# A change to a kernel

A Trainium2 kernel in Tile. Each change is traced through the code before it is run; then its result is given, and at the end why.

## The inputs

From the reference program:

~~~python
D_MODEL = 2048
BATCH = 1
SEQ = 256
DEPTH = 2
CHUNK = 64
Q_BLOCK = 128
D_MIX = D_MODEL
D_ATT = D_MIX // 2
D_SSM = D_MIX - D_ATT
N_HEADS = 8
HEAD_DV = D_ATT // N_HEADS
HEAD_DK = HEAD_DV // 2
SSM_GROUP = 16
N_GROUPS = D_SSM // SSM_GROUP
STATE = 64
N_BUCKETS = 32
MAX_DISTANCE = 128
EPS = 1e-6
NEG_INF = -1e30
D_IN = 4 * D_ATT + 2 * D_SSM
kernel_name = "hybrid_diffattn_s5_parallel_heads"
_drawn_inputs = setup_inputs
def setup_inputs(seed: int = 0) -> dict:
    key = jax.random.key(seed)
    ks = jax.random.split(key, 20)
    f32 = jnp.float32
    nrm = lambda k, shape, s: jax.random.normal(k, shape, f32) * s
    x = jax.random.normal(ks[0], (BATCH, SEQ, D_MODEL), f32)
    rel_bias = nrm(ks[1], (N_BUCKETS, N_HEADS), 0.1)
    pre_norm_g = 1.0 + nrm(ks[2], (DEPTH, D_MODEL), 0.02)
    post_norm_g = 1.0 + nrm(ks[3], (DEPTH, D_MODEL), 0.02)
    w_in = nrm(ks[4], (DEPTH, D_MODEL, D_IN), D_MODEL ** -0.5)
    lambda_q1 = nrm(ks[5], (DEPTH, HEAD_DK), 0.1)
    lambda_k1 = nrm(ks[6], (DEPTH, HEAD_DK), 0.1)
    lambda_q2 = nrm(ks[7], (DEPTH, HEAD_DK), 0.1)
    lambda_k2 = nrm(ks[8], (DEPTH, HEAD_DK), 0.1)
    subln_g = 1.0 + nrm(ks[9], (DEPTH, HEAD_DV), 0.02)
    ssm_a_re = -0.5 + nrm(ks[10], (DEPTH, N_GROUPS, STATE), 0.01)
    ssm_a_im = (math.pi * jnp.arange(STATE, dtype=f32))[None, None, :] + nrm(ks[11], (DEPTH, N_GROUPS, STATE), 0.01)
    ssm_log_dt = jax.random.uniform(ks[12], (DEPTH, N_GROUPS), f32, math.log(1e-3), math.log(1e-1))
    ssm_b_re = nrm(ks[13], (DEPTH, N_GROUPS, STATE, SSM_GROUP), (2 * SSM_GROUP) ** -0.5)
    ssm_b_im = nrm(ks[14], (DEPTH, N_GROUPS, STATE, SSM_GROUP), (2 * SSM_GROUP) ** -0.5)
    ssm_c_re = nrm(ks[15], (DEPTH, N_GROUPS, SSM_GROUP, STATE), (2 * STATE) ** -0.5)
    ssm_c_im = nrm(ks[16], (DEPTH, N_GROUPS, SSM_GROUP, STATE), (2 * STATE) ** -0.5)
    ssm_d = nrm(ks[17], (DEPTH, D_SSM), 1.0)
    w_glu = nrm(ks[18], (DEPTH, D_SSM, 2 * D_SSM), D_SSM ** -0.5)
    w_out = nrm(ks[19], (DEPTH, D_MIX, D_MODEL), D_MIX ** -0.5)
    return {"x": x, "rel_bias": rel_bias, "pre_norm_g": pre_norm_g, "post_norm_g": post_norm_g,
            "w_in": w_in, "lambda_q1": lambda_q1, "lambda_k1": lambda_k1,
            "lambda_q2": lambda_q2, "lambda_k2": lambda_k2, "subln_g": subln_g,
            "ssm_a_re": ssm_a_re, "ssm_a_im": ssm_a_im, "ssm_log_dt": ssm_log_dt,
            "ssm_b_re": ssm_b_re, "ssm_b_im": ssm_b_im, "ssm_c_re": ssm_c_re,
            "ssm_c_im": ssm_c_im, "ssm_d": ssm_d, "w_glu": w_glu, "w_out": w_out}
def setup_inputs(seed=0):
    import zlib
    import numpy as np
    out = dict(_drawn_inputs(seed))
    spreads = {}
    factors = {'subln_g': 2.802,
     'ssm_a_re': 8.0,
     'ssm_b_re': 3.039,
     'ssm_b_im': 3.097,
     'ssm_c_re': 3.063,
     'ssm_c_im': 3.01}
    for name, (base, spread) in spreads.items():
        noise = np.random.default_rng([zlib.crc32(name.encode()), seed]).standard_normal(out[name].shape)
        drawn = base * np.exp(spread * noise) if base else spread * noise
        out[name] = __import__('jax').numpy.asarray(drawn.astype(out[name].dtype))
    for name, factor in factors.items():
        out[name] = (out[name] * factor).astype(out[name].dtype)
    return out
~~~

## The kernel

This version passes the check below. Parts that the changes do not touch are left out, as marked.

~~~python
import math
from collections import deque
from contextlib import ExitStack
import concourse.bass as bass
import concourse.tile as tile
from concourse import mybir
from concourse._compat import with_exitstack
from concourse.masks import make_identity
F32 = mybir.dt.float32
F32R = mybir.dt.float32r
I32 = mybir.dt.int32
AF = mybir.ActivationFunctionType
ALU = mybir.AluOpType
AX = mybir.AxisListType
DEPTH = 2
D = 2048
HEADS = 8
NPAIR = 32
EPS = 1e-6
NK = 3.0 / 16.0
DK = math.sqrt(D)
NEG = -1e30
MAGIC = 12582912.0
SC = 70
Y0 = (80, 77)
W1 = 1
W2 = 3
TB = 38
PG = 1
CAP = 1500.0
RES = 0.0
SA = 51
SD = 2
SB = (75, 65)
SE = (2, 2)
PB = (80, 79)
PD = (1, 1)
F0 = 7
EB = 400
W3 = 4
WB = 1
LT = 6
LB = 2
SX = 144
NA = 2
TPS = ([(0, 1024), (1024, 1024)], [(0, 512), (512, 768), (1280, 768)])
WY = 2
UB = 1500
YS = (3, 3)
GELU_C = math.sqrt(2.0 / math.pi)
BUCKET_STARTS = [0, 1, 2, 3, 4, 5, 6, 7, 8, 12, 16, 23, 32, 46, 64, 91]
COL = {"q": 0, "k": 1024, "v": 2048, "za": 3072, "u": 4096, "zs": 5120}
@with_exitstack
def hybrid_trunk(ctx: ExitStack, tc, x, rel_bias, pre_norm_g, post_norm_g, w_in, lambda_q1, lambda_k1,
# ... lines 55 to 57 left out
    V, A, P, G, SY = nc.vector, nc.scalar, nc.tensor, nc.gpsimd, nc.sync
    cp = ctx.enter_context(tc.tile_pool(name="cp", bufs=1))
    rp = ctx.enter_context(tc.tile_pool(name="rp", bufs=1))
    wp = ctx.enter_context(tc.tile_pool(name="wp", bufs=5))
    sp = ctx.enter_context(tc.tile_pool(name="sp", bufs=3))
    tp = ctx.enter_context(tc.tile_pool(name="tp", bufs=3))
    t5 = ctx.enter_context(tc.tile_pool(name="t5", bufs=2))
    ty = ctx.enter_context(tc.tile_pool(name="ty", bufs=1))
    scp = ctx.enter_context(tc.tile_pool(name="sc", bufs=1))
    st = ctx.enter_context(tc.tile_pool(name="st", bufs=2))
    pa = ctx.enter_context(tc.tile_pool(name="pa", bufs=4, space=bass.MemoryType.PSUM))
    pb = ctx.enter_context(tc.tile_pool(name="pb", bufs=4, space=bass.MemoryType.PSUM))
    dp = ctx.enter_context(tc.tile_pool(name="dp", bufs=1, space=bass.MemoryType.DRAM))
    def R(i, name, dt=F32):
        return rp.tile([128, 2048], dt, tag=f"r{i}", name=name)
    def side(name):
        return pb.tile([128, 512], F32, tag="side", name=name)
    def acc(name):
        return pa.tile([128, 512], F32, tag="acc", name=name)
    def tmp(name):
        return tp.tile([128, 256], F32, tag="tmp", name=name)
    def tmp5(name):
        return t5.tile([128, 512], F32, tag="tmp5", name=name)
    load = [0.0]
    pload = [0.0]
    def tpose(o, i, idn):
        P.transpose(o, i, idn)
        pload[0] += 0.85 * i.shape[0]
    def cost(o):
        n = 1
        for d in o.shape[1:]:
            n *= d
        load[0] += 68 + n / 0.96
        return 68 + n / 0.96
    def mm4(o, l, r, start, stop):
        n, m = r.shape[-1], l.shape[-1]
        pload[0] += max(4 * n, 512) / 2.4 / (128 // max(m, 32)) * (1.0 if m > 64 else 1.7)
        mm(o, l, r, start, stop)
    def mm(o, l, r, start, stop):
        P.matmul(o, lhsT=l, rhs=r, start=start, stop=stop, skip_group_check=True)
    def tt(o, a, b, op):
        V.tensor_tensor(o, a, b, op=op)
        return cost(o)
    def mul(o, a, b):
        return tt(o, a, b, ALU.mult)
    def stt(o, a, s, b, op0, op1):
        V.scalar_tensor_tensor(out=o, in0=a, scalar=s, in1=b, op0=op0, op1=op1)
        return cost(o)
    def ts(o, a, s1, s2, op0, op1=None):
        if op1 is None:
            V.tensor_scalar(o, a, s1, None, op0=op0)
        else:
            V.tensor_scalar(o, a, s1, s2, op0=op0, op1=op1)
        return cost(o)
    def act(o, i, f, **kw):
        A.activation(out=o, in_=i, func=f, **kw)
    ident = cp.tile([128, 128], F32, name="ident")
    ones = cp.tile([128, 128], F32, name="ones")
    eye16 = cp.tile([128, 16], F32, name="eye16")
    bias = cp.tile([128, HEADS, 256], F32, name="bias")
    prm = cp.tile([128, 50], F32, name="prm")
    apow = cp.tile([128, 2, 64, 4], F32, name="apow")
    a4s = cp.tile([128, 2, 64], F32, name="a4s")
    cf = cp.tile([128, 2, 64], F32, name="cf")
    nlam = cp.tile([128, 2], F32, name="nlam")
    rbc = cp.tile([128, 256], F32, name="rbc")
    rst = cp.tile([128, 2, 2], F32, name="rst")
    ssx = cp.tile([128, 2, 5], F32, name="ssx")
    sso = cp.tile([128, 2, 5], F32, name="sso")
    t0t = cp.tile([128, 8, 64], F32, name="t0t")
    kt = cp.tile([128, 4, 2, 64], F32, name="kt")
    tabs = dp.tile([128, 3072], F32, name="tabs")
    tab = dp.tile([8, 384], F32, name="tab")
    uds = dp.tile([128, 2048], F32, name="uds")
    xsave = dp.tile([256, D], F32, name="xsave")
# ... lines 133 to 148 left out
    NCH = len(chunks)
    LAYER = NCH // DEPTH
    raw = {}
    split = {}
    def emit_dma(hs):
        if hs >= 2 * NCH:
            return
        l, seg, b = chunks[hs // 2]
        h = hs % 2
        t = wp.tile([128, 1024], F32, tag="raw", name="raw")
        raw[hs] = t
        if seg in ("u", "q", "k"):
            c0 = COL[seg] + 128 * b
            src = w_in_v[l][:, 8 * h:8 * h + 8, c0:c0 + 128]
        elif seg == "glu":
            k0, c0 = 4 * (b % 2) + 2 * h, 1024 * (1 - b // 2 % 2) + 512 * (b // 4)
            src = w_glu_v[l][:, k0:k0 + 2, c0:c0 + 512]
        elif seg == "U4":
            src = w_in_v[l][:, 4 * b + 2 * h:4 * b + 2 * h + 2, COL["u"]:COL["u"] + 512]
        elif seg == "out":
            k0, c0 = 4 * (b % 4) + 2 * h, 512 * (b // 4)
            src = w_out_v[l][:, k0:k0 + 2, c0:c0 + 512]
        else:
            k0, c0 = 4 * (b % 4) + 2 * h, COL[seg] + 512 * (b // 4)
            src = w_in_v[l][:, k0:k0 + 2, c0:c0 + 512]
        tv = t.rearrange("p (k c) -> p k c", k=src.shape[1])
        if hs == 0:
            for kk in range(2):
                SY.dma_start(out=tv[:, kk], in_=src[:, kk])
        else:
            SY.dma_start(out=tv, in_=src)
    weave = deque()
    late = {}
    urgent = deque()
    def fill(budget, force=False):
        while (budget > 0 and weave) or (urgent and (force or budget > 0)):
            if urgent:
                try:
                    budget -= next(urgent[0])
                except StopIteration:
                    urgent.popleft()
            if not weave or budget <= 0:
                continue
            try:
                budget -= next(weave[0])
            except StopIteration:
                weave.popleft()
    def emit_hi(hs, halves=False):
        if hs >= 2 * NCH:
            return
        if hs >= 2 * NCH - LT:
            hold = R((2, 3, 4, 5, 6, 8)[hs - 2 * NCH + LT], "hold", F32R)
            hi = hold[:, 0:1024]
            late[hs] = hold[:, 1024:2048]
        elif hs == 2 * LAYER - LB:
            hold = rp.tile([128, 2048], F32R, tag="U", name="hold")
            hi = hold[:, 0:1024]
            late[hs] = hold[:, 1024:2048]
        else:
            hi = sp.tile([128, 1024], F32R, tag="hi", name="hi")
        for p in range(1 + halves):
            c = slice(512 * p, 512 * p + 512) if halves else slice(0, 1024)
            act(hi[:, c], raw[hs][:, c], AF.Copy)
        split[hs] = (hi, None)
    def emit_lo(hs, budget, halves=False):
        if hs >= 2 * NCH:
            return
        src, hi = raw.pop(hs), split[hs][0]
        lo = late[hs] if hs in late else sp.tile([128, 1024], F32R, tag="lo", name="lo")
        hf = hi.bitcast(F32)
        if (weave and budget > 0) or urgent:
            budget = UB if urgent else budget
            fill(budget / 3)
            for p in range(2):
                c = slice(512 * p, 512 * p + 512)
                tt(lo[:, c], src[:, c], hf[:, c], ALU.subtract)
                fill(budget / 3)
        elif halves:
            for p in range(2):
                c = slice(512 * p, 512 * p + 512)
                tt(lo[:, c], src[:, c], hf[:, c], ALU.subtract)
        else:
            tt(lo, src, hf, ALU.subtract)
        split[hs] = (hi, lo)
    def newton_ops(o, v, n, i=0):
        y = st.tile([128, n], F32, tag=f"nwy{n}{i}", name="nwy")
        h = st.tile([128, n], F32, tag=f"nwh{n}{i}", name="nwh")
        yield ts(y.bitcast(I32), v.bitcast(I32), -0.5, float(0x5F380000), ALU.mult, ALU.add)
        yield mul(h, y, y)
        yield mul(h, h, v)
        yield stt(h, h, -10.0 / 3.0, h, ALU.add, ALU.mult)
        yield ts(v, v, 9.0 / 64.0, None, ALU.mult)
        yield stt(y, h, 5.0, y, ALU.add, ALU.mult)
        yield mul(h, y, y)
        yield mul(h, h, v)
        yield stt(o, h, -3.0, y, ALU.add, ALU.mult)
    def newton(o, v, n):
        for _ in newton_ops(o, v, n):
            pass
    S = {}
    gens = []
    starts = {}
    def at(hs, g):
        starts.setdefault(hs, []).append(g)
    waiting = {}
    def advance(g):
        waiting.pop(g, None)
        try:
            r = next(g)
            if r:
                waiting[g] = r
        except StopIteration:
            gens.remove(g)
    def run_first(hs):
        gens.extend(starts.pop(hs, []))
        for g in list(gens):
            if g not in waiting:
                advance(g)
    def run_second():
        room = 4
        again = True
        while again:
            again = False
            for g in list(gens):
                if waiting.get(g, 9) <= room:
                    room -= waiting[g]
                    advance(g)
                    again = True
    def until(key):
        while key not in S:
            yield
    def load_params():
        pt = R(7, "pt")
        SY.dma_start(out=pt[0:32, 0:128], in_=pre_norm_g.rearrange("l (k p) -> (l k) p", p=128))
        bt = R(8, "bt0")
        G.dma_start(out=pt[0:64, 128:256], in_=ssm_a_re.rearrange("l (m g) p -> (l m) (g p)", g=2))
        G.dma_start(out=pt[64:128, 128:256], in_=ssm_a_im.rearrange("l (m g) p -> (l m) (g p)", g=2))
        G.dma_start(out=pt[0:64, 256:258], in_=ssm_log_dt.rearrange("l (m g) -> (l m) g", g=2))
        G.dma_start(out=bt[0:32, 0:384], in_=onehot)
        G.dma_start(out=bt[0:32, 384:392], in_=rel_bias)
        G.dma_start(out=bt[0:16, 1408:1536], in_=ssm_d.rearrange("l (k p) -> (l k) p", p=128))
        G.dma_start(out=bt[16:18, 1408:1536], in_=subln_g)
        for i, v in enumerate((lambda_q1, lambda_k1, lambda_q2, lambda_k2)):
            G.dma_start(out=bt[0:2, 512 + 64 * i:576 + 64 * i], in_=v)
        S["pt"], S["bt0"] = pt, bt
    def params_gen():
        pt, bt = S["pt"], S["bt0"]
        V.tensor_copy(pt[0:64, 384:512].rearrange("p (g q) -> p g q", g=2),
                      pt[0:64, 256:258].unsqueeze(2).to_broadcast([64, 2, 64]))
        V.tensor_reduce(out=eye16, in_=ident.rearrange("p (a c) -> p c a", a=8), axis=AX.X, op=ALU.add)
        yield
        yield 2
        ps = side("psp")
        tpose(ps[:, 0:128], pt[:, 128:256], ident)
        tpose(ps[:, 128:192], pt[0:64, 384:512], ident[0:64, 0:64])
        mm4(ps[0:8, 192:512], bt[0:32, 384:392], bt[0:32, 0:320], True, True)
        ps2 = side("psp2")
        mm4(ps2[0:8, 0:64], bt[0:32, 384:392], bt[0:32, 320:384], True, True)
        tpose(ps2[:, 64:82], bt[0:18, 1408:1536], ident[0:18, 0:18])
        w = pt[:, 512:].rearrange("p (a c) -> p a c", c=64)
        names = {}
        def T(nm):
            names.setdefault(nm, len(names))
            return w[:, names[nm]]
        act(T("ar"), ps[:, 0:64], AF.Copy)
        act(T("ai"), ps[:, 64:128], AF.Copy)
        act(T("ld"), ps[:, 128:192], AF.Copy)
        act(bt[0:8, 1024:1344], ps[0:8, 192:512], AF.Copy)
        act(bt[0:8, 1344:1408], ps2[0:8, 0:64], AF.Copy)
        act(prm[:, 32:50], ps2[:, 64:82], AF.Copy)
        weave.append(params_ops(T, bt))
        SY.dma_start(out=tab, in_=bt[0:8, 1024:1408])
        yield from until("lam")
        yield 1
        psl = side("psl")
        mm4(psl[:, 0:2], ones[0:2], bt[0:2, 1796:1798], True, True)
        for l in range(2):
            ts(nlam[:, l:l + 1], psl[:, l:l + 1], -(0.8 - 0.6 * math.exp(-0.3 * l)), None, ALU.add)
        S["params"] = True
        while cur[0] < TB:
            yield
        SY.dma_start(out=tabs, in_=tab.rearrange("h r -> (h r)").unsqueeze(0).to_broadcast([128, 3072]))
        for _ in range(8):
            yield
        SY.dma_start(out=bias, in_=bass.AP(tensor=tabs.tensor, offset=tabs.offset + 127,
                                          ap=[[3071, 128], [384, 8], [1, 256]]))
        G.memset(bias[0:64, :, 192:256], NEG)
    def both(*gs):
        gs = list(gs)
        while gs:
            for g in list(gs):
                try:
                    yield next(g)
                except StopIteration:
                    gs.remove(g)
# ... lines 344 to 385 left out
        pr = [apow[:, 0, :, e] for e in range(4)]
# ... lines 387 to 389 left out
        def cf_ops():
            yield ts(T("nr"), pr[0], 1.0, None, ALU.subtract)
            yield mul(T("den"), T("ar"), T("ar"))
            yield mul(T("d2"), T("ai"), T("ai"))
            yield tt(T("den"), T("den"), T("d2"), ALU.add)
            V.reciprocal(out=T("den"), in_=T("den"))
            yield cost(T("den"))
            for o, p, q, op in ((0, T("nr"), pi[0], ALU.add), (1, pi[0], T("nr"), ALU.subtract)):
                yield mul(T("d2"), p, T("ar"))
                yield mul(T("d3"), q, T("ai"))
                yield tt(T("d2"), T("d2"), T("d3"), op)
                yield mul(cf[:, o], T("d2"), T("den"))
        def pow_ops():
            for e, s, o in ((1, 0, 0), (2, 1, 0), (3, 1, 1)):
                yield mul(T("p2"), pr[s], pr[o])
                yield mul(T("p3"), pi[s], pi[o])
                yield tt(pr[e], T("p2"), T("p3"), ALU.subtract)
                yield mul(T("p2"), pr[s], pi[o])
                yield mul(T("p3"), pi[s], pr[o])
                yield tt(pi[e], T("p2"), T("p3"), ALU.add)
# ... lines 410 to 414 left out
        lv = bt[0:2, 512:768].rearrange("p (a b d) -> p a b d", a=2, b=2)
        yield mul(lm, lv[:, :, 0], lv[:, :, 1])
        le = bt[0:2, 1792:1794]
        V.tensor_reduce(out=le, in_=lm, axis=AX.X, op=ALU.add)
# ... lines 419 to 423 left out
    def prep_gen(l, slots):
        K = f"{l}"
# ... lines 426 to 431 left out
        for a, src in enumerate((ssm_b_re, ssm_b_im)):
            SY.dma_start(out=bv[:, a], in_=src[l].rearrange("(m g) p c -> (g p) m c", g=2))
        cd = cn.rearrange("p (a b d q) -> p a b d q", a=2, b=8, d=2)
        for a, src in enumerate((ssm_c_re, ssm_c_im)):
            for d in range(2):
                SY.dma_start(out=cd[:, a, :, d], in_=src[l].rearrange("(b g) c p -> (g c) b p", g=8))
        for _ in range(4 if l else 6):
# ... lines 439 to 458 left out
        if l == 0:
            zb = rp.tile([128, 4096], F32, tag="big", name="zb")
# ... lines 461 to 542 left out
    def g_ops(l, ccv, tcn, gslots):
        while f"cmfree{l}" not in S:
            yield 100
        apl = [apow[:, a, 32 * l:32 * l + 32, :] for a in range(2)]
        gs = []
        for hf in range(2):
            gc = R(gslots[hf], "gc")
            gv = gc.rearrange("p (m a e c) -> p m a e c", m=16, a=2, e=4)
            ms = slice(16 * hf, 16 * hf + 16)
            cc = [ccv[:, a, ms].unsqueeze(2).to_broadcast([128, 16, 4, 16]) for a in range(2)]
            ap = [apl[a][:, ms].unsqueeze(3).to_broadcast([128, 16, 4, 16]) for a in range(2)]
# ... lines 554 to 563 left out
    def build(l, m):
        xt = S["xt"]
        pss = [side("psx")]
        pss.append(side("psx") if m == 0 else pss[0])
        for t in range(2):
            for i in range(2):
                k = 2 * m + i
                tpose(pss[i][:, 256 * i + 128 * t:256 * i + 128 * t + 128], xt[t][:, 128 * k:128 * k + 128], ident)
        for i in range(2):
            k = 2 * m + i
            act(S["hthi"][:, k], pss[i][:, 256 * i:256 * i + 256], AF.Copy, scale=pre_g[l][:, k:k + 1])
        for i in range(2):
            k = 2 * m + i
            stt(S["htlo"][:, k], pss[i][:, 256 * i:256 * i + 256], pre_g[l][:, k:k + 1],
                S["hthi"].bitcast(F32)[:, k], ALU.mult, ALU.subtract)
    def rstd_gen(l):
        xt = S["xt"]
        for n in range(4):
            for t in range(2):
                j = tmp5("junk")
                act(j, xt[t][:, 512 * n:512 * n + 512], AF.Square, accum_out=ssx[:, t, n:n + 1])
            yield
        dg = tmp("dg")
        def ops():
            v = st.tile([128, 2], F32, tag="nv", name="nv")
            V.tensor_reduce(out=v, in_=ssx, axis=AX.X, op=ALU.add)
            yield 70
            yield from newton_ops(rst[:, 0], v, 2)
            yield ts(rst[:, 1], rst[:, 0], -0.5 * NK * DK, None, ALU.mult)
            yield ts(rst[:, 0], rst[:, 0], -NK * DK, None, ALU.mult)
            for t in range(2):
                yield ts(dg[:, 128 * t:128 * t + 128], ident, rst[:, 0, t:t + 1], None, ALU.mult)
            S[f"rst{l}"] = True
        urgent.append(ops())
# ... lines 598 to 600 left out
        mm4(ps[:, 0:256], ones, dg, True, True)
        act(rbc, ps[:, 0:256], AF.Copy)
        S[f"rbc{l}"] = True
        yield
    def u_store(b0):
        cut = lambda t: t.rearrange("p (m b c) -> p m (b c)", m=4, b=8)[:, :, 64 * b0:64 * b0 + 256]
        SY.dma_start(out=cut(uds), in_=cut(S["u"]))
    def u_load(b0):
        src = uds.rearrange("(q g n) (m r) -> g m n q r", q=4, g=2, m=4)
        dst = S["U"].rearrange("p (q b) c -> p q (b c)", q=4)
        c = slice(64 * b0, 64 * b0 + 256)
        for g in range(2):
            for m in range(4):
                r = 64 * g + 16 * m
                SY.dma_start(out=dst[r:r + 16, :, c], in_=src[g, m, :, :, c])
    def toep_gen(l):
        S["t0"] = R(0, "t0").rearrange("p (j k i q c) -> p j k i q c", j=4, k=2, i=4, q=4)
# ... lines 618 to 635 left out
    def s_gen(l):
        yield from until(f"wi{l}")
        H = rp.tile([128, 2, NPAIR, 64], F32, tag="big", name="H")
        S["H"] = H
        G.memset(H[:, :, :, 0:1], 0.0)
        U = S["U"]
# ... lines 642 to 660 left out
    def scan_ops(l):
        H = S["H"]
        ar = apow[:, 0, 32 * l:32 * l + 32, 3].unsqueeze(1).to_broadcast([128, 2, 32])
        ai = a4s[:, :, 32 * l:32 * l + 32]
        for s in range(2, 64):
            t1 = scp.tile([128, 2, 32], F32, tag="sc1", name="sc1")
            t2 = scp.tile([128, 2, 32], F32, tag="sc2", name="sc2")
            yield mul(t1, H[:, :, :, s - 1], ar) + SC
            yield mul(t2, H[:, ::-1, :, s - 1], ai)
            yield tt(t1, t1, H[:, :, :, s], ALU.add) + SC
            yield tt(H[:, :, :, s], t1, t2, ALU.add) + SC
        S[f"h{l}"] = True
    def y_gen(l, j):
        H, U = S["H"], S["U"]
# ... lines 675 to 679 left out
        py = [side("psy"), side("psz")]
# ... lines 681 to 694 left out
        yt = ty.tile([128, 1024], F32, tag="y", name="y")
# ... lines 696 to 703 left out
        act(sq, sq, AF.Tanh, scale=GELU_C)
# ... lines 705 to 711 left out
        pg = side("psg")
# ... lines 713 to 715 left out
        hv = S["ghi"].rearrange("p (b c i) -> p i b c", b=8, i=4)[:, :, 2 * j:2 * j + 2]
        lv = S["glo"].rearrange("p (b c i) -> p i b c", b=8, i=4)[:, :, 2 * j:2 * j + 2]
# ... lines 718 to 721 left out
    BLK = (slice(256, 384), slice(0, 256))
    def soft_gen(l, h):
        q, k = S["q"], S["k"]
        if h == 0:
            S["att"] = R(2, "att")
            S["as"] = st.tile([128, 3, 16], F32, tag="as", name="as")
# ... lines 728 to 738 left out
        mx = st.tile([128, 4], F32, tag="mx", name="mx")
        sm = st.tile([128, 4], F32, tag="sm", name="sm")
# ... lines 741 to 751 left out
        V.reciprocal(out=rc, in_=sm.rearrange("p (m b) -> p m b", m=2))
        load[0] += 72
        cc = st.tile([128, 2], F32, tag="cc", name="cc")
# ... lines 755 to 758 left out
    def pv_gen(l, h):
# ... lines 760 to 767 left out
        wt = scp.tile([128, 384], F32, tag="wt", name="wt")
# ... lines 769 to 782 left out
        if h % 4 == 3:
            w = slice(2 * (h - 3), 2 * (h - 3) + 8)
            sc = st.tile([128, 8], F32, tag=f"scal{h // 4}", name="scal")
            lam_init = 0.8 - 0.6 * math.exp(-0.3 * l)
            def ops():
                a = st.tile([128, 8], F32, tag="a8", name="a8")
                yield mul(a, s1[:, 2, w], s1[:, 0, w])
                yield stt(a, a, 1.0 / 128, s1[:, 0, w], ALU.mult, ALU.mult)
                yield ts(a, a, EPS, None, ALU.add)
                yield from newton_ops(sc, a, 8)
                yield stt(sc, sc, -NK * (1.0 - lam_init), s1[:, 0, w], ALU.mult, ALU.mult)
                yield mul(sc.rearrange("p (h t) -> p h t", t=2), sc.rearrange("p (h t) -> p h t", t=2),
                          rst[:, 1].unsqueeze(1).to_broadcast([128, 4, 2]))
                S[f"scal{l}{h // 4}"] = sc
# ... lines 797 to 814 left out
    def evac(l, seg, b, ac):
# ... lines 816 to 822 left out
        elif seg in ("q", "k"):
            stt(S[seg][:, 256 * b:256 * b + 256], ac[0][:, 0:256], 0.125 if seg == "q" else 1.0, rbc, ALU.mult, ALU.mult)
        elif seg == "v":
            for t in range(2):
                c0 = 1024 * t + 512 * (b // 4)
                act(S["v"][:, c0:c0 + 512], ac[t], AF.Copy, scale=rst[:, 0, t:t + 1])
        elif seg in ("za", "zs"):
            th = []
            for t in range(2):
                th.append(tmp5("th"))
                act(th[t], ac[t], AF.Tanh, scale=rst[:, 1, t:t + 1])
            yield
            for t in range(2):
                c0 = 1024 * t + 512 * (b // 4)
                stt(S[seg][:, c0:c0 + 512], th[t], 1.0, ac[t], ALU.add, ALU.mult)
        elif seg == "glu":
            n = b // 4
            if b % 4 == 1:
                S["th"] = [tmp5("thg") for _ in range(2)]
                for t in range(2):
                    act(S["th"][t], ac[t], AF.Tanh, scale=0.25)
                yield
                for t in range(2):
                    c0 = 1024 * t + 512 * n
                    stt(S["th"][t], S["th"][t], 1.0, S["zs"][:, c0:c0 + 512], ALU.add, ALU.mult)
            else:
                g = S["th"]
                for t in range(2):
                    stt(g[t], ac[t], rst[:, 1, t:t + 1], g[t], ALU.mult, ALU.mult)
                yield
                for p in range(2):
# ... lines 854 to 860 left out
                    psv = ps.rearrange("p (i c) -> p i c", i=2)
                    act(S["mxhi"][:, k:k + 2], psv, AF.Copy, scale=0.25)
                    stt(S["mxlo"][:, k:k + 2], psv, 0.25, S["mxhi"].bitcast(F32)[:, k:k + 2], ALU.mult, ALU.subtract)
        elif seg == "out":
            n = b // 4
            for t in range(2):
                j = tmp5("junk")
                act(j, ac[t], AF.Square, accum_out=sso[:, t, n:n + 1])
            if n == 3:
                for t in range(2):
                    act(S["mg"][:, t, 1536:2048], ac[t], AF.Copy, scale=-NK * DK)
                return
            for t in range(2):
                stt(S["mg"][:, t, 512 * n:512 * n + 512], ac[t], -NK * DK, S["pg"][:, 512 * n:512 * n + 512], ALU.mult, ALU.mult)
        yield
    def main(hs, only=None):
        i, h = divmod(hs, 2)
        l, seg, b = chunks[i]
        hi, lo = split[hs]
        if seg == "U4":
            if i % LAYER == 0 and h == 0:
                S["acc"] = [acc(f"ac{j}") for j in range(4)]
            hv = hi.rearrange("p (k c) -> p k c", k=2)
            lv = lo.rearrange("p (k c) -> p k c", k=2)
            def one(kk, j):
                k = 4 * b + 2 * h + kk
                o = S["acc"][j][:, 0:256]
                c = slice(128 * j, 128 * j + 128)
                mm(o, hv[:, kk, c], S["hthi"][:, k], k == 0, False)
                mm(o, hv[:, kk, c], S["htlo"][:, k], False, False)
                mm(o, lv[:, kk, c], S["hthi"][:, k], False, k == 15)
            if b == 3 and h == 1:
                for j in range(4):
                    for kk in range(2):
                        one(kk, j)
            else:
                for kk in range(2):
                    for j in range(4):
                        one(kk, j)
            done = b == 3 and h == 1
        elif seg in ("u", "q", "k"):
            if h == 0:
                S["acc"] = [side("acu") if i % LAYER == 4 else acc("ac")]
            o = S["acc"][0][:, 0:256]
            hv = hi.rearrange("p (k c) -> p k c", k=8)
            lv = lo.rearrange("p (k c) -> p k c", k=8)
            for kk in range(8):
                k = 8 * h + kk
                mm(o, hv[:, kk], S["hthi"][:, k], k == 0, False)
                mm(o, hv[:, kk], S["htlo"][:, k], False, False)
                mm(o, lv[:, kk], S["hthi"][:, k], False, k == 15)
            done = h == 1
        else:
            nb = 2 if seg == "glu" else 4
            if b % nb == 0 and h == 0:
                S["acc"] = [acc("ac0"), acc("ac1")]
            hv = hi.rearrange("p (k c) -> p k c", k=2)
            lv = lo.rearrange("p (k c) -> p k c", k=2)
            if seg == "glu":
                assert f"y{l}{(2 * b + h) % 4}" in S
                ah, al = (S[n].rearrange("p (k c) -> p k c", k=8) for n in ("ghi", "glo"))
            else:
                ah, al = (S["mxhi"], S["mxlo"]) if seg == "out" else (S["hthi"], S["htlo"])
            done = b % nb == nb - 1 and h == 1
            kl = 4 * nb - 1
            if only is not None:
                done = False
                order = ((0, only), (1, only))
            else:
                order = ((0, 0), (1, 0), (0, 1), (1, 1)) if done else ((0, 0), (0, 1), (1, 0), (1, 1))
            for kk, t in order:
                k = 4 * (b % nb) + 2 * h + kk
                o = S["acc"][t]
                c = slice(128 * t, 128 * t + 128)
                mm(o, ah[:, k, c], hv[:, kk], k == 0, False)
                mm(o, ah[:, k, c], lv[:, kk], False, False)
                mm(o, al[:, k, c], hv[:, kk], False, k == kl)
        if done:
            S["done"] = evac(l, seg, b, S["acc"])
    def norm_ops(t):
        v = st.tile([128, 1], F32, tag=f"nv{t}", name="nv")
        V.tensor_reduce(out=v, in_=sso[:, t], axis=AX.X, op=ALU.add)
        yield
        yield from newton_ops(S["rs2"][:, t:t + 1], v, 1, t)
    def rowend(t):
        j = tmp5("junk")
        act(j, S["acc"][t], AF.Square, accum_out=sso[:, t, 3:4])
        act(S["mg"][:, t, 1536:2048], S["acc"][t], AF.Copy, scale=-NK * DK)
        for _ in norm_ops(t):
            pass
    def late_mg(eng, ts=(0, 1)):
        for t in ts:
            eng.tensor_tensor(S["mg"][:, t, 1536:2048], S["mg"][:, t, 1536:2048], S["pg"][:, 1536:2048], op=ALU.mult)
    def add_ops(l, t, pieces, store):
        xt, mg = S["xt"], S["mg"]
        for c0, n in pieces:
            c = slice(c0, c0 + n)
            stt(xt[t][:, c], mg[:, t, c], S["rs2"][:, t:t + 1], xt[t][:, c], ALU.mult, ALU.add)
            if store:
                dst = out[0] if l == DEPTH - 1 else xsave
                SY.dma_start(out=dst[128 * t:128 * t + 128, c], in_=xt[t][:, c])
            yield
    def residual(l, c0, n):
        for t in range(2):
            for _ in add_ops(l, t, [(c0, n)], True):
                pass
    def hooks(l, s):
# ... lines 968 to 979 left out
        if s == 96:
            S["mxhi"] = rp.tile([128, 16, 256], F32R, tag="hthi", name="mxhi")
            S["mxlo"] = rp.tile([128, 16, 256], F32R, tag="htlo", name="mxlo")
        if s == 104:
            S["pg"] = R(7, "pg")
            SY.dma_start(out=S["pg"], in_=post_norm_g[l].unsqueeze(0).to_broadcast([128, D]))
        if s == 112:
            S["mg"] = rp.tile([128, 2, D], F32, tag="big", name="mg")
        if s == 96 and l + 1 < DEPTH:
            S["prep"] = prep_gen(l + 1, (8, (8, 2), (4, 3)))
            at(cur[0], S["prep"])
        if s == 124:
            S["xt"] = [R(0, "xt0"), R(1, "xt1")]
            for t in range(2):
                src = x[0] if l == 0 else xsave
                SY.dma_start(out=S["xt"][t], in_=src[128 * t:128 * t + 128])
        if s == 11:
            S["U"] = rp.tile([128, NPAIR, 64], F32, tag="U", name="U")
# ... lines 998 to 1016 left out
        for h in range(8):
            if s == 96 + h:
                at(cur[0], attfin_gen(l, h))
    def warm(n):
        w = acc("warm")
        for _ in range(n):
            mm(w[:, 0:128], ones, ones, True, True)
    cur = [0]
    BUDS = (2250.0, 2200.0)
    BUDL = 2100.0
    with tc.manual_schedule():
        V.memset(ones, 1.0)
        make_identity(nc, ident)
        V.memset(ssx[:, :, 4:5], EPS * D)
        V.memset(sso[:, :, 4:5], EPS * D)
        S["xt"] = [R(0, "xt0"), R(1, "xt1")]
        def load_x(n):
            for t in range(2):
                SY.dma_start(out=S["xt"][t][:, 512 * n:512 * n + 512], in_=x[0, 128 * t:128 * t + 128, 512 * n:512 * n + 512])
        act(cf[:, 0, 0:2], ones[:, 0:2], AF.Tanh)
        load_params()
        load_x(0)
        emit_dma(0)
        emit_dma(1)
        load_x(1)
        emit_dma(2)
        load_x(2)
        emit_dma(3)
        emit_dma(4)
        load_x(3)
        warm(6)
        ps = side("psg")
        P.transpose(ps[:, 0:32], S["pt"][0:32, 0:128], ident[0:32, 0:32])
        act(prm[:, 0:32], ps[:, 0:32], AF.Copy)
        warm(W1)
        at(PG, params_gen())
        at(2, prep_gen(0, (3, (1, 7), (4, 8))))
        S["done"] = None
        bal = 0.0
        for hs in range(2 * NCH):
            cur[0] = hs
            i, h = divmod(hs, 2)
            l, s = divmod(hs, 2 * LAYER)
            load[0] = pload[0] = 0.0
            if s == 0:
                if S["done"] is not None:
                    for _ in S["done"]:
                        pass
                    S["done"] = None
                if l:
                    S["rs2"] = st.tile([128, 2], F32, tag="rs2", name="rs2")
                    rowend(0)
                    for _ in add_ops(l - 1, 0, [(0, 512)], False):
                        pass
                    for q in range(hs - LB, hs):
                        main(q, 1)
                S["hthi"] = rp.tile([128, 16, 256], F32R, tag="hthi", name="hthi")
                S["htlo"] = rp.tile([128, 16, 256], F32R, tag="htlo", name="htlo")
                if l:
                    S["wfree"] = True
                    for _ in range(NA):
                        advance(S["prep"])
                    warm(W3)
                    rowend(1)
                    for _ in add_ops(l - 1, 1, [(0, 256), (256, 256)], False):
                        pass
                build(l, 0)
                if not l:
                    emit_hi(0, True)
                    emit_lo(0, 0, True)
                build(l, 1)
                if l:
                    for t in range(2):
                        SY.dma_start(out=xsave[128 * t:128 * t + 128, 0:512], in_=S["xt"][t][:, 0:512])
                    residual(l - 1, 512, 256)
                else:
                    emit_hi(1)
                    emit_lo(1, 0)
                    emit_dma(5)
                    warm(W2)
            emit_dma(hs + 6)
            if S["done"] is not None:
                gens.insert(0, S["done"])
                S["done"] = None
            hooks(l, s)
            if hs + 2 not in split:
                emit_hi(hs + 2)
            if l and 1 <= s <= 3:
                residual(l - 1, 512 * s + 256, 256)
                if s == 1:
                    late_mg(V)
                if s < 3:
                    residual(l - 1, 512 * s + 512, 256)
            run_first(hs)
            bal = min(bal, CAP) + (BUDL if not l and s >= 44 else BUDS[l]) + pload[0] - load[0] - 1130
            load[0] = 0.0
            emit_lo(hs + 2, 0 if s >= SX else min(bal, EB) if s < F0 else bal - RES)
            bal -= max(0.0, load[0] - 1130)
            held = hs in late or 2 * LAYER - LB <= hs < 2 * LAYER
            main(hs, 0 if held else None)
            pload[0] = 0.0
            run_second()
            bal += pload[0]
            if s < 6:
                build(l, s + 2)
        S["rs2"] = st.tile([128, 2], F32, tag="rs2", name="rs2")
        for t in range(2):
            if t:
                for q in range(2 * NCH - LT, 2 * NCH):
                    main(q, 1)
            rowend(t)
            late_mg(G, (t,))
            for _ in add_ops(DEPTH - 1, t, TPS[t], True):
                pass
        assert not gens and not weave and not starts, (gens, weave, starts)
_INS = ["x", "rel_bias", "pre_norm_g", "post_norm_g", "w_in", "lambda_q1", "lambda_k1", "lambda_q2", "lambda_k2",
        "subln_g", "ssm_a_re", "ssm_a_im", "ssm_log_dt", "ssm_b_re", "ssm_b_im", "ssm_c_re", "ssm_c_im", "ssm_d",
        "w_glu", "w_out"]
_OUTS = [((1, 256, 2048), "float32")]
def _onehot(np):
    o = np.zeros((32, 384), np.float32)
    for r in range(383):
        rel = r - 255
        n = abs(rel)
        b = max(i for i, s in enumerate(BUCKET_STARTS) if s <= n)
        o[b + (16 if rel > 0 else 0), r] = 1.0
    return o
def kernel(**inputs):
    import numpy as _np
# ... lines 1146 to 1148 left out
    from concourse.bass_utils import run_bass_kernel_spmd as _run
    nc = _bacc.Bacc("TRN2", target_bir_lowering=False, num_devices=1)
    arrays, args = {}, []
    for name in _INS:
        a = _np.ascontiguousarray(inputs[name])
        arrays[f"in_{name}_dram"] = a
        args.append(nc.dram_tensor(f"in_{name}_dram", a.shape, _mybir.dt.from_np(a.dtype), kind="ExternalInput").ap())
    a = _onehot(_np)
    arrays["in_onehot_dram"] = a
    args.append(nc.dram_tensor("in_onehot_dram", a.shape, _mybir.dt.from_np(a.dtype), kind="ExternalInput").ap())
    for i, (shape, dtype) in enumerate(_OUTS):
        dt = _mybir.dt.from_np(_np.dtype(dtype))
        args.append(nc.dram_tensor(f"out_{i}_dram", shape, dt, kind="ExternalOutput").ap())
    with _tile.TileContext(nc) as tc:
        hybrid_trunk(tc, *args)
    r = _run(nc, [arrays], core_ids=[0])
    return r.results[0]["out_0_dram"]
~~~

## The check

Each version is built for the chip and then run in the instruction-level simulator with its race detector on. The run must end, and the outputs must be finite and agree with the reference within bounds. A version can fail by a data race, a semaphore race, a deadlock, NaN or inf, wrong values, a read of memory that it has not written, or a refusal by the build. The simulator fills memory that was never written with NaN and refuses most reads of bytes that still belong to an earlier tile. Tile gives a tile its slot at its first write; tiles of one tag take their slots in the order in which the code first writes them, while other ready work may be reordered; a deadlock over slots is found when the kernel is built.

## Change 1, to the kernel above

~~~diff
--- before.py
+++ after.py
@@ -23,8 +23,8 @@
 MAGIC = 12582912.0
 SC = 70
 Y0 = (80, 77)
-W1 = 1
-W2 = 3
+W5 = 2
+W2 = 2
 TB = 38
 PG = 1
 CAP = 1500.0
@@ -38,12 +38,12 @@
 F0 = 7
 EB = 400
 W3 = 4
-WB = 1
+WB = 2
 LT = 6
 LB = 2
 SX = 144
 NA = 2
-TPS = ([(0, 1024), (1024, 1024)], [(0, 512), (512, 768), (1280, 768)])
+TPS = ([(0, 1024), (1024, 1024)], [(0, 768), (768, 768), (1536, 512)])
 WY = 2
 UB = 1500
 YS = (3, 3)
@@ -193,7 +193,7 @@
                 budget -= next(weave[0])
             except StopIteration:
                 weave.popleft()
-    def emit_hi(hs, halves=False):
+    def emit_hi(hs, halves=False, parts=(0, 1)):
         if hs >= 2 * NCH:
             return
         if hs >= 2 * NCH - LT:
@@ -205,16 +205,17 @@
             hi = hold[:, 0:1024]
             late[hs] = hold[:, 1024:2048]
         else:
-            hi = sp.tile([128, 1024], F32R, tag="hi", name="hi")
-        for p in range(1 + halves):
+            hi = split[hs][0] if hs in split else sp.tile([128, 1024], F32R, tag="hi", name="hi")
+        for p in parts if halves else (0,):
             c = slice(512 * p, 512 * p + 512) if halves else slice(0, 1024)
             act(hi[:, c], raw[hs][:, c], AF.Copy)
-        split[hs] = (hi, None)
-    def emit_lo(hs, budget, halves=False):
+        split[hs] = (hi, split[hs][1] if hs in split else None)
+    def emit_lo(hs, budget, halves=False, parts=(0, 1)):
         if hs >= 2 * NCH:
             return
-        src, hi = raw.pop(hs), split[hs][0]
-        lo = late[hs] if hs in late else sp.tile([128, 1024], F32R, tag="lo", name="lo")
+        src, (hi, lo) = raw[hs], split[hs]
+        if lo is None:
+            lo = late[hs] if hs in late else sp.tile([128, 1024], F32R, tag="lo", name="lo")
         hf = hi.bitcast(F32)
         if (weave and budget > 0) or urgent:
             budget = UB if urgent else budget
@@ -224,16 +225,27 @@
                 tt(lo[:, c], src[:, c], hf[:, c], ALU.subtract)
                 fill(budget / 3)
         elif halves:
-            for p in range(2):
+            for p in parts:
                 c = slice(512 * p, 512 * p + 512)
                 tt(lo[:, c], src[:, c], hf[:, c], ALU.subtract)
         else:
             tt(lo, src, hf, ALU.subtract)
         split[hs] = (hi, lo)
+        if parts[-1]:
+            raw.pop(hs)
     def newton_ops(o, v, n, i=0):
         y = st.tile([128, n], F32, tag=f"nwy{n}{i}", name="nwy")
         h = st.tile([128, n], F32, tag=f"nwh{n}{i}", name="nwh")
         yield ts(y.bitcast(I32), v.bitcast(I32), -0.5, float(0x5F380000), ALU.mult, ALU.add)
+        if n == 1:
+            w = st.tile([128, n], F32, tag=f"nww{i}", name="nww")
+            act(w, v, AF.Copy, scale=9.0 / 64.0)
+            yield stt(h, y, y, v, ALU.mult, ALU.mult)
+            yield stt(h, h, -10.0 / 3.0, h, ALU.add, ALU.mult)
+            yield stt(y, h, 5.0, y, ALU.add, ALU.mult)
+            yield stt(h, y, y, w, ALU.mult, ALU.mult)
+            yield stt(o, h, -3.0, y, ALU.add, ALU.mult)
+            return
         yield mul(h, y, y)
         yield mul(h, h, v)
         yield stt(h, h, -10.0 / 3.0, h, ALU.add, ALU.mult)
@@ -277,9 +289,13 @@
     def until(key):
         while key not in S:
             yield
+    def load_x(c0, n, engines=(SY, SY)):
+        for t, e in enumerate(engines):
+            e.dma_start(out=S["xt"][t][:, c0:c0 + n], in_=x[0, 128 * t:128 * t + 128, c0:c0 + n])
     def load_params():
         pt = R(7, "pt")
-        SY.dma_start(out=pt[0:32, 0:128], in_=pre_norm_g.rearrange("l (k p) -> (l k) p", p=128))
+        A.dma_start(out=pt[0:32, 0:128], in_=pre_norm_g.rearrange("l (k p) -> (l k) p", p=128))
+        load_x(0, 256, (SY, A))
         bt = R(8, "bt0")
         G.dma_start(out=pt[0:64, 128:256], in_=ssm_a_re.rearrange("l (m g) p -> (l m) (g p)", g=2))
         G.dma_start(out=pt[64:128, 128:256], in_=ssm_a_im.rearrange("l (m g) p -> (l m) (g p)", g=2))
@@ -569,6 +585,8 @@
             for i in range(2):
                 k = 2 * m + i
                 tpose(pss[i][:, 256 * i + 128 * t:256 * i + 128 * t + 128], xt[t][:, 128 * k:128 * k + 128], ident)
+            if l and not m and not t:
+                warm(W5)
         for i in range(2):
             k = 2 * m + i
             act(S["hthi"][:, k], pss[i][:, 256 * i:256 * i + 256], AF.Copy, scale=pre_g[l][:, k:k + 1])
@@ -866,37 +884,37 @@
             for t in range(2):
                 j = tmp5("junk")
                 act(j, ac[t], AF.Square, accum_out=sso[:, t, n:n + 1])
-            if n == 3:
-                for t in range(2):
-                    act(S["mg"][:, t, 1536:2048], ac[t], AF.Copy, scale=-NK * DK)
-                return
             for t in range(2):
-                stt(S["mg"][:, t, 512 * n:512 * n + 512], ac[t], -NK * DK, S["pg"][:, 512 * n:512 * n + 512], ALU.mult, ALU.mult)
-        yield
-    def main(hs, only=None):
+                scaled(t, n, ac[t])
+        yield
+    def main(hs, only=None, part=None):
         i, h = divmod(hs, 2)
         l, seg, b = chunks[i]
         hi, lo = split[hs]
         if seg == "U4":
-            if i % LAYER == 0 and h == 0:
+            if i % LAYER == 0 and h == 0 and not part:
                 S["acc"] = [acc(f"ac{j}") for j in range(4)]
             hv = hi.rearrange("p (k c) -> p k c", k=2)
             lv = lo.rearrange("p (k c) -> p k c", k=2)
-            def one(kk, j):
+            def one(kk, j, pr=None):
                 k = 4 * b + 2 * h + kk
                 o = S["acc"][j][:, 0:256]
                 c = slice(128 * j, 128 * j + 128)
-                mm(o, hv[:, kk, c], S["hthi"][:, k], k == 0, False)
-                mm(o, hv[:, kk, c], S["htlo"][:, k], False, False)
-                mm(o, lv[:, kk, c], S["hthi"][:, k], False, k == 15)
+                if pr in (None, 0):
+                    mm(o, hv[:, kk, c], S["hthi"][:, k], k == 0, False)
+                if pr in (None, 1):
+                    mm(o, hv[:, kk, c], S["htlo"][:, k], False, False)
+                if pr in (None, 2):
+                    mm(o, lv[:, kk, c], S["hthi"][:, k], False, k == 15)
             if b == 3 and h == 1:
                 for j in range(4):
                     for kk in range(2):
                         one(kk, j)
             else:
-                for kk in range(2):
-                    for j in range(4):
-                        one(kk, j)
+                for kk in range(2) if part is None else (part,):
+                    for pr in (None,) if part != 0 else range(3):
+                        for j in range(4):
+                            one(kk, j, pr)
             done = b == 3 and h == 1
         elif seg in ("u", "q", "k"):
             if h == 0:
@@ -942,15 +960,21 @@
         V.tensor_reduce(out=v, in_=sso[:, t], axis=AX.X, op=ALU.add)
         yield
         yield from newton_ops(S["rs2"][:, t:t + 1], v, 1, t)
-    def rowend(t):
+    def rowend(t, last=False):
         j = tmp5("junk")
         act(j, S["acc"][t], AF.Square, accum_out=sso[:, t, 3:4])
-        act(S["mg"][:, t, 1536:2048], S["acc"][t], AF.Copy, scale=-NK * DK)
+        if last:
+            scaled(t, 3, S["acc"][t])
+        else:
+            act(S["mg"][:, t, 1536:2048], S["acc"][t], AF.Copy, scale=-NK * DK)
         for _ in norm_ops(t):
             pass
-    def late_mg(eng, ts=(0, 1)):
-        for t in ts:
-            eng.tensor_tensor(S["mg"][:, t, 1536:2048], S["mg"][:, t, 1536:2048], S["pg"][:, 1536:2048], op=ALU.mult)
+    def scaled(t, n, ac):
+        c = slice(512 * n, 512 * n + 512)
+        stt(S["mg"][:, t, c], ac, -NK * DK, S["pg"][:, c], ALU.mult, ALU.mult)
+    def late_mg():
+        for t in range(2):
+            mul(S["mg"][:, t, 1536:2048], S["mg"][:, t, 1536:2048], S["pg"][:, 1536:2048])
     def add_ops(l, t, pieces, store):
         xt, mg = S["xt"], S["mg"]
         for c0, n in pieces:
@@ -1030,25 +1054,22 @@
         V.memset(ssx[:, :, 4:5], EPS * D)
         V.memset(sso[:, :, 4:5], EPS * D)
         S["xt"] = [R(0, "xt0"), R(1, "xt1")]
-        def load_x(n):
-            for t in range(2):
-                SY.dma_start(out=S["xt"][t][:, 512 * n:512 * n + 512], in_=x[0, 128 * t:128 * t + 128, 512 * n:512 * n + 512])
+        load_params()
         act(cf[:, 0, 0:2], ones[:, 0:2], AF.Tanh)
-        load_params()
-        load_x(0)
         emit_dma(0)
+        load_x(256, 256)
         emit_dma(1)
-        load_x(1)
+        load_x(512, 256)
         emit_dma(2)
-        load_x(2)
+        load_x(768, 256)
         emit_dma(3)
+        load_x(1024, 512)
         emit_dma(4)
-        load_x(3)
-        warm(6)
+        load_x(1536, 512)
+        warm(7)
         ps = side("psg")
         P.transpose(ps[:, 0:32], S["pt"][0:32, 0:128], ident[0:32, 0:32])
         act(prm[:, 0:32], ps[:, 0:32], AF.Copy)
-        warm(W1)
         at(PG, params_gen())
         at(2, prep_gen(0, (3, (1, 7), (4, 8))))
         S["done"] = None
@@ -1078,22 +1099,28 @@
                         advance(S["prep"])
                     warm(W3)
                     rowend(1)
+                    for _ in range(2):
+                        advance(S["prep"])
                     for _ in add_ops(l - 1, 1, [(0, 256), (256, 256)], False):
                         pass
+                if not l:
+                    emit_hi(0, True, (0,))
+                    emit_lo(0, 0, True, (0,))
                 build(l, 0)
                 if not l:
-                    emit_hi(0, True)
-                    emit_lo(0, 0, True)
+                    emit_hi(0, True, (1,))
+                    emit_lo(0, 0, True, (1,))
+                    warm(W2)
+                    main(0, part=0)
+                    emit_hi(1)
+                    emit_lo(1, 0)
                 build(l, 1)
                 if l:
                     for t in range(2):
                         SY.dma_start(out=xsave[128 * t:128 * t + 128, 0:512], in_=S["xt"][t][:, 0:512])
                     residual(l - 1, 512, 256)
                 else:
-                    emit_hi(1)
-                    emit_lo(1, 0)
                     emit_dma(5)
-                    warm(W2)
             emit_dma(hs + 6)
             if S["done"] is not None:
                 gens.insert(0, S["done"])
@@ -1104,7 +1131,7 @@
             if l and 1 <= s <= 3:
                 residual(l - 1, 512 * s + 256, 256)
                 if s == 1:
-                    late_mg(V)
+                    late_mg()
                 if s < 3:
                     residual(l - 1, 512 * s + 512, 256)
             run_first(hs)
@@ -1113,7 +1140,7 @@
             emit_lo(hs + 2, 0 if s >= SX else min(bal, EB) if s < F0 else bal - RES)
             bal -= max(0.0, load[0] - 1130)
             held = hs in late or 2 * LAYER - LB <= hs < 2 * LAYER
-            main(hs, 0 if held else None)
+            main(hs, 0 if held else None, None if hs else 1)
             pload[0] = 0.0
             run_second()
             bal += pload[0]
@@ -1124,8 +1151,7 @@
             if t:
                 for q in range(2 * NCH - LT, 2 * NCH):
                     main(q, 1)
-            rowend(t)
-            late_mg(G, (t,))
+            rowend(t, True)
             for _ in add_ops(DEPTH - 1, t, TPS[t], True):
                 pass
         assert not gens and not weave and not starts, (gens, weave, starts)
~~~

### Trace

1. The hunks in order.
- Constants: `W1` goes, `W5` and `W2` are 2, `WB` becomes 2, and the second `TPS` row is recut.
- `emit_hi`/`emit_lo` gain `parts` (tags `hi`, `lo`, `raw`).
- `newton_ops` gets an `n == 1` branch with a new tag `nww{i}`.
- `load_x` moves out and takes queues; `load_params` uses the ACT queue.
- `build` gets `warm(W5)` (tag `acc`).
- `evac` loses its `n == 3` branch and calls `scaled`.
- `main` gets `part`, and `one` gets `pr` (four `acc` banks).
- `rowend` gets `last`; `late_mg` moves fully to VectorE.
- The start, the `s == 0` block, the `main` call and the tail are reordered.

2. Half-wise split of chunk 0.
- `emit_hi(0, True, (0,))` finds 0 absent from `split`, takes a `hi` tile, writes columns 0:512 and stores `(hi, None)`.
- `emit_lo(0, 0, True, (0,))` takes a `lo` tile and writes 0:512. `weave` and `urgent` are empty before any `run_first`, so the `halves` arm is the one taken. `parts[-1]` is 0, so `raw[0]` stays.
- The second pair reuses `split[hs][0]` and the stored `lo`, writes 512:1024 and pops.
- All other calls use the default `(0, 1)`: the full tile is written, then a pop. The `hold` tiles still pass through `late`.
- Both halves of both tiles are written once.

3. Does `main(0, part=0)` read anything not yet built?
- The test `i % LAYER == 0 and h == 0` under `seg == "U4"` indicates chunk 0 is U4; the `chunks` list itself is left out.
- With `part=0`, `not part` is true and four `acc` tiles are taken.
- kk is 0 only, and pr runs 0, 1, 2 with j 0 to 3 inside. k is 0, so operands are `hthi[:, 0]`, `htlo[:, 0]`, `hv[:, 0]`, `lv[:, 0]`.
- `build(0, 0)` writes k = 0 and 1 of both, and columns 0:512 of `hi`/`lo` are done. The operands are covered.

4. Accumulation flags.
- pr 0 issues `k == 0` as start for j = 0 to 3. Each j has its own [128, 512] F32 tile, 2 KiB, one bank. By the Trainium skill's PSUM page, a first matmul clears the bits of its own bank only, so interleaving four j groups clears nothing of a neighbour.
- Later `main(0, None, 1)`: `None if hs else 1` gives 1, `not part` is false, so `S["acc"]` is kept. kk is 1, pr is `(None,)`, k is 1, start false. Each of k = 0 and k = 1 contributes three products once.
- For hs = 1 and beyond `part` is None: kk 0 and 1, as before. At hs = 2 * LAYER the fresh allocation happens since `not None` is true. The last trip, b 3 h 1, still takes the j-outer arm and stops on k == 15.

5. Could the `acc` slots lock? There are four.
- Start: `warm(7)` takes one, `warm(2)` the next, then four tiles for U4. Warm tiles have no reader, so their release needs only their own matmuls, earlier on the same engine.
- Layer 1: `ac0` and `ac1` are last read in `rowend(0)` and `rowend(1)`. `warm(W3)` comes between them and takes a slot outside the two; `warm(W5)` comes after both, and the four U4 tiles after that.
- Every allocation follows, in code order, the last use of what it displaces. No cycle is found there.

6. In-order engines at the start.
- PE order: transposes of build 0, warm, chunk 0's first products, transposes of build 1.
- ACT: hi half, hthi 0 and 1, hi half, hi 1.
- VectorE: lo half, htlo 0 and 1, lo half, lo 1.
- Each need is emitted earlier in program order.
- `emit_dma(5)` wants the slot of raw 0, whose reads precede it; `emit_dma(6)` wants raw 1's, read by `emit_hi(1)` and `emit_lo(1, 0)`. `hi` has three slots, holding 0, 1 and 2 at hs 0. Nothing waits on something later.

7. Input loads.
- Columns 0:256, 256:512, 512:768, 768:1024, 1024:1536, 1536:2048 cover 2048 for both tiles.
- `S["xt"]` is set above `load_params()`. One piece and `pt[0:32, 0:128]` go out on the ACT queue, plain HWDGE copies, which the Trainium skill's DMA page allows there. That page says that two DMAs through the same engine are not ordered, but the regions are disjoint and Tile makes readers wait on completion.
- The layer 1 reload in `hooks` uses its own loop, not `load_x`.

8. Does the new Newton branch compute the same value?
- Old: h = y²v, h = (h − 10/3)h, y = (h + 5)y, then h = y²·(9/64)v, o = (h − 3)y.
- New: `w` = 9v/64 is made by ACT, `stt(h, y, y, v, mult, mult)` gives y·y·v, then the same two steps, then y·y·w and the same end.
- `v` is no longer overwritten; the seed and first product read the raw sum, as before.
- `y` is [128, 1] F32, a legal per-partition scalar; pool tiles act as access patterns, as `tabs.tensor` and `tabs.offset` show. Same-engine staleness, warned of on the VectorE page, is covered by Tile's tracked dependencies on `h`, `y` and `w`.
- `nww0`/`nww1` hold four bytes per slot per partition before padding; the total space sum cannot be formed from the printed lines.

9. Was the removed `n == 3` branch of `evac` reachable?
- Both hs of the last out chunk are held: LB = 2 in layer 0, LT = 6 in layer 1. `main(hs, 0)` and `main(q, 1)` set `done = False`, so `evac` never sees n 3. Columns 1536:2048 come from `rowend`.

10. Tail.
- `rowend(t, True)` lets ACT square `acc[t]` while `scaled` reads it on VectorE: the same bank, two engines. Is that a collision? Tile orders same-bank accesses of two engines within a tensor, so no. `stt` has one PSUM input and `pg` in SBUF, which is legal.
- The values equal the old copy times `pg`. The removed GpSimd multiply leaves no reader behind.
- `TPS[1]` is 768 + 768 + 512 = 2048; the piece at 1536 follows `scaled`.
- In layer 0 `last` is false, and `late_mg()` at s 1 precedes the first residual touching 1536, at s 2.

11. Two extra `advance(S["prep"])`.
- These run steps 3 and 4 after `wfree` before `build(1, 0)`. `advance` would raise from `gens.remove` if the generator had already ended, and a step might claim a tag early. The body of `prep_gen` is partly left out, so this cannot be settled; the printed lines show no reader of its slots between the old and new places.
- `WB` is read only in unseen lines, and no other printed line names `W1`. Budget shifts from `late_mg` and Newton only move weave work.

12. Weighing.
- No printed line yields a fault. The riskiest new access is the early `main(0, part=0)`, closed by `build(l, 0)` and the second `emit_lo` above it, and by `not part` keeping the accumulators. The remaining doubt is the early steps of `prep_gen`. A pass is the forecast.

Verdict before the run: it passes the check (chance of passing: 87 in 100).

### Result

The version passed the check. It also gave the right result on a Trainium2 chip.

## Why change 1 passed

A near version read memory that it had not written, or went out of bounds:

~~~text
RuntimeError: Attempt to read data for sbuf tensor lo_186 (id: 34) accessed memory that's uninitialized
~~~

From that version to this one:

~~~diff
--- before.py
+++ after.py
@@ -210,5 +210,5 @@
             c = slice(512 * p, 512 * p + 512) if halves else slice(0, 1024)
             act(hi[:, c], raw[hs][:, c], AF.Copy)
-        split[hs] = (hi, None)
+        split[hs] = (hi, split[hs][1] if hs in split else None)
     def emit_lo(hs, budget, halves=False, parts=(0, 1)):
         if hs >= 2 * NCH:
~~~

The riskiest place is the half-wise split of chunk 0. `emit_hi` and `emit_lo` each run twice on hs 0, and the four calls share one entry of `split`. The order is `emit_hi(0, True, (0,))`, `emit_lo(0, 0, True, (0,))`, `build(l, 0)`, then both again with `(1,)`, then `main(0, part=0)`.

The first `emit_lo` stores a `lo` tile with columns 0:512 written. The second `emit_hi` must leave that tile in the entry, and `split[hs] = (hi, split[hs][1] if hs in split else None)` does so. The second `emit_lo` then finds `lo` set, skips allocation and writes 512:1024 of the same tile.

In the near version the line was `split[hs] = (hi, None)`. The second `emit_lo` met `if lo is None`, took a fresh `lo` and wrote only 512:1024 of it. `main(0, part=0)` reads `lv[:, 0]`, columns 0:512, in its `pr` 2 products. Those bytes of the new tile were never written, which fits the message's uninitialized read of `lo_186`; the exact reading instruction is likely that one, since the message does not name it. That the simulator refuses this read of never-written bytes comes from the message.

The trace in hindsight. The forecast was right. Step 2 decided it: the second pair "reuses `split[hs][0]` and the stored `lo`", and "Both halves of both tiles are written once." Step 2 did not quote the `split[hs]` line that keeps the stored tile, though its claim depends on it. Step 3 then matched the reads of columns 0:512 to those writes. Step 12 gives one wrong credit: it has the second `emit_lo` close the early `main(0, part=0)`, but that call reads only columns 0:512 of `lo`, which the first `emit_lo` wrote, as step 3 needs; the second writes 512:1024. 

Steps 3 and 11 leaned on left-out lines: the `chunks` list, and the body of `prep_gen` behind the two extra `advance` calls. Step 8 left the space total open, and step 9 took the layer boundary from `LB` and `LT`. The pass settles the `prep_gen` doubt and the space doubt for this version in the build and simulator. The stated right result on a chip covers that run too.

To carry over. When a helper that filled a tile in one call is split into calls by part, follow the shared bookkeeping entry through every call in order, and check that no later call resets the handle of a tile already partly written.
